# A change to a kernel

A Trainium2 kernel in raw Bass. Each change is traced through the code before it is run; then its result is given, and at the end why.

## The inputs

From the reference program:

~~~python
D_MODEL = 1024
BATCH = 1
SEQ = 1024
DEPTH = 1
DEC_BATCH = 8
DEC_SEQ = 1
PAST_LEN = 4096
PAGE_SIZE = 128
A_HEADS = 4
A_DH = 64
B_HEADS = 4
B_DH = 64
CMP_BLOCK = 64
SEL_BLOCK = 64
TOPK_BLOCKS = 16
WINDOW = 512
C_HEADS = 4
C_DK = 32
C_DV = 64
C_RANK = 16
GLA_TAU = 16.0
GLA_CHUNK = 64
M_HEADS = 4
M_DH = 64
N_BRANCH = 4
BRANCH_W = 256
N_GROUPS = 4
E_PER_GROUP = 4
N_EXPERTS = N_GROUPS * E_PER_GROUP
TOP_IN_GROUP = 2
D_EXPERT = 256
N_BUCKETS = 32
MAX_DIST = 128
QBLK = 128
EPS = 1e-6
BIG = 1e9
N_IN = sum(w for _, w in IN_LAYOUT)
kernel_name = 'hybrid_sb_nsa_gla_hmoe_step'
~~~

The reference program's inputs, by name, type and shape:

~~~text
x_prompt: float32 [1, 1024, 1024]
x_sample: float32 [8, 1, 1024]
mem_prompt: float32 [1, 256, 1024]
cache_sb_k: float32 [1, 320, 128, 4, 64]
cache_sb_v: float32 [1, 320, 128, 4, 64]
cache_nsa_cmp_k: float32 [1, 320, 128, 64]
cache_nsa_cmp_v: float32 [1, 320, 128, 64]
cache_nsa_sel_k: float32 [1, 320, 128, 64]
cache_nsa_sel_v: float32 [1, 320, 128, 64]
cache_nsa_win_k: float32 [1, 8, 512, 64]
cache_nsa_win_v: float32 [1, 8, 512, 64]
state_gla: float32 [1, 8, 4, 32, 64]
cache_mem_k: float32 [1, 8, 256, 4, 64]
cache_mem_v: float32 [1, 8, 256, 4, 64]
page_table: int32 [8, 32]
norm_mix_g: float32 [1, 1024]
norm_ffn_g: float32 [1, 1024]
norm_mem_g: float32 [1, 1024]
w_in: float32 [1, 1024, 6556]
gla_gate_up: float32 [1, 16, 128]
gla_gate_b: float32 [1, 128]
gla_norm_g: float32 [1, 64]
nsa_pe_k: float32 [1, 64, 64]
nsa_pe_v: float32 [1, 64, 64]
nsa_phi_k: float32 [1, 64, 64]
nsa_phi_v: float32 [1, 64, 64]
nsa_qn_g: float32 [1, 64]
nsa_kn_g: float32 [1, 3, 64]
mem_qn_g: float32 [1, 64]
mem_kn_g: float32 [1, 64]
w_mem_kv: float32 [1, 1024, 512]
w_branch: float32 [1, 4, 256, 1024]
w_out: float32 [1, 1024, 1024]
rel_bias: float32 [32, 4]
w_grp: float32 [1, 1024, 4]
b_grp: float32 [1, 4]
w_rt: float32 [1, 1024, 16]
b_rt: float32 [1, 16]
w_eg: float32 [1, 16, 1024, 256]
w_eu: float32 [1, 16, 1024, 256]
w_ed: float32 [1, 16, 256, 1024]
~~~

## The kernel

This version passes the check below. Parts that the changes do not touch are left out, as marked.

~~~python
import math
from contextlib import ExitStack
import numpy as np
import concourse.bass as bass
from concourse import mybir
F32 = mybir.dt.float32
F32R = mybir.dt.float32r
I32 = mybir.dt.int32
U32 = mybir.dt.uint32
ALU = mybir.AluOpType
ACT = mybir.ActivationFunctionType
AX = mybir.AxisListType
D = 1024
KD = D // 128
SEQ = 1024
NT = SEQ // 128
NB = 8
NCOL = SEQ + NB
# ... lines 19 to 22 left out
NP1 = 2460
CH = 492
NCH = NP1 // CH
# ... lines 26 to 45 left out
NEAR = 384
NSEL, NWIN = 33, 5
def shape_constants():
    p = np.arange(128)
    a, b = p[:, None], p[None, :]
    same = (a // 64) == (b // 64)
# ... lines 52 to 61 left out
    c["hcol"] = np.stack([p < 64, p >= 64], 1)
# ... lines 63 to 91 left out
    at, out, cols = {}, [], 0
    for name, v in c.items():
        v = np.broadcast_to(v, (128, v.shape[1])).astype(np.float32)
        at[name] = (cols, v.shape[1])
        cols += v.shape[1]
        out.append(v)
    return at, np.ascontiguousarray(np.concatenate(out, 1))
def distance_onehots():
    p = np.arange(128)
    parts = [onehot(np.arange(OHC) - 1023)]
    r = np.arange(NSEL)[:, None]
    parts.append(onehot(np.where(r < 32, PAST - 32 * p[None] - r, np.where(p[None] == 0, 0, -1))).reshape(33, -1))
    r = np.arange(NWIN)[:, None]
    parts.append(onehot(np.where(r < 4, 512 - 4 * p[None] - r, np.where(p[None] == 0, 0, -1))).reshape(33, -1))
    parts.append(onehot(PAST - 64 * np.arange(64) - 63))
    parts.append(onehot(255 - np.arange(NEAR)))
# ... lines 108 to 111 left out
class Chain:
# ... lines 113 to 121 left out
    def leave(self, trips, unrolled=1):
        assert self.n == self.per * unrolled, f"chain {self.sem}: {self.n} steps in the body"
# ... lines 124 to 126 left out
def build(nc, I, O, consts_at, C_d, OH_d, RO_d, stages):
    ctx = ExitStack()
    with ctx:
        ctx.enter_context(nc.allow_non_contiguous_dma(reason="small gains and biases"))
        def sb(name, shape, dt=F32):
            return ctx.enter_context(nc.sbuf_tensor(name, shape, dt))
# ... lines 133 to 140 left out
        hT_d = nc.dram_tensor("hT_scratch", [128, KD, SEQ], F32).ap()
        srow_h = nc.dram_tensor("sample_rows", [NB, RW], F32)
        srow_d = srow_h.ap()
        skew_d = nc.dram_tensor("near_bias", [128, 4, NEAR], F32)
# ... lines 145 to 149 left out
        def K(name, r=128):
            a, w = consts_at[name]
            return cst[0:r, a:a + w] if a < c_early else late[0:r, a - c_early:a - c_early + w]
        eps = sb("eps", [128, 1])
        one = sb("one", [128, 1])
# ... lines 155 to 159 left out
        pe_kv = sb("pe_kv", [64, 2, 64])
        phi_kv = sb("phi_kv", [64, 2, 64])
        pe_mean = sb("pe_mean", [64, 2])
        gate_up = sb("gate_up", [16, 128])
        gate_b = sb("gate_b", [1, 128])
        tab = sb("tab", [33, 4])
        TT = sb("TT", [128, 8, SEQ])
        OT = sb("OT", [128, 8, NCOL])
        kmT = sb("kmT", [64, 2, 16])
        hT_s = sb("hT_s", [128, KD, NB])
        idx_all = sb("page_rows", [128, 9 * NB], I32)
        small = sb("small", [128, SMALL])
        ksum = small[:, SMALL - 1024:].rearrange("p (b n d) -> p b n d", b=NB, n=2)
        first_stages = ctx.enter_context(ExitStack())
        def sb1(name, shape):
            return first_stages.enter_context(nc.sbuf_tensor(name, shape, F32))
        VA = sb1("VA", [128, NT, 256])
        VSt = sb1("VSt", [128, NT, 64])
# ... lines 178 to 184 stand in the diff
        xt = early[:, 0:1024]
        xn = early[:, 1024:2048]
        hTs = early[:, 2048:3072].rearrange("p (j t) -> p j t", j=KD)
        sqx = early[:, 3072:4096]
        late_w = c_late - c_early
        late = arena[:, 0:late_w]
        cursor, room = [0], [small]
        def tmp(*dims, r=128):
            n = int(np.prod(dims))
            v = room[0][0:r, cursor[0]:cursor[0] + n]
            cursor[0] += n
            assert cursor[0] <= SMALL, cursor[0]
            if len(dims) == 2:
                return v.rearrange("p (a b) -> p a b", a=dims[0])
            if len(dims) == 3:
                return v.rearrange("p (a b c) -> p a b c", a=dims[0], b=dims[1])
            return v
        P = tmp(NP1)
# ... lines 203 to 230 left out
        km8 = TT[0:8, 5, :].rearrange("p (a b) -> p a b", a=8)
        oh8 = TT[0:8, 6, :].rearrange("p (a b) -> p a b", a=8)
        S0s = TT[:, 4, 0:512].rearrange("p (a b) -> p a b", a=8)
        S1s = TT[:, 4, 512:1024].rearrange("p (a b) -> p a b", a=8)
        qTm = tmp(8, 8)
        PS = ctx.enter_context(nc.psum_tensor("PS", [128, 4096], F32))
        def bank(b, n=1):
            return PS[:, b * 512:(b + n) * 512]
# ... lines 239 to 255 left out
        x_first = [xt, OT[:, 4, 0:SEQ], OT[:, 5, 0:SEQ]]
# ... lines 257 to 261 left out
        stage1 = ExitStack()
        block = stage1.enter_context(nc.Block())
# ... lines 264 to 270 left out
        def _(sp_e):
# ... lines 272 to 287 left out
            load(TT[0:8, 6, :], C_d[0:8, c_late:c_late + 1024])
# ... lines 289 to 296 left out
            for n, (a, b) in enumerate((("nsa_pe_k", "nsa_phi_k"), ("nsa_pe_v", "nsa_phi_v"))):
# ... lines 298 to 358 left out
        def _(pool):
            def tile(i):
                for dst, src, w in ((VA, SBV, 256), (VSt, VS, 64), (VWt, VW, 64), (NGt, NG, 12)):
                    if dst is VA:
# ... lines 363 to 371 left out
        def _(act):
# ... lines 373 to 416 left out
            def tile(i, R, ahead=False):
# ... lines 418 to 435 left out
                if i is not None:
                    cols = bass.ds(i * 128, 128)
                    act.wait_ge(qn_tp, m + 1)
                    A(TT[:, 0:8, cols], bank(0, 2).rearrange("p (a b) -> p a b", a=8), ACT.Copy)
# ... lines 440 to 467 left out
                if i is not None:
# ... lines 469 to 478 left out
                    A(OT[:, 4:8, cols], bank(7).rearrange("p (a b) -> p a b", a=4), ACT.Copy).then_inc(ot_evac, 1)
                    if ahead:
                        evacuate(nx, 128, (4,))
                else:
                    act.wait_ge(ot_tp, 1)
                    A(OT[:, 4:6, SEQ:NCOL], bank(7)[:, 0:256].rearrange("p (a b) -> p a b", a=2)[:, :, 0:8],
# ... lines 485 to 495 left out
        def _(dve):
# ... lines 497 to 541 left out
            def tile(i, R, ahead=False):
# ... lines 543 to 556 left out
                def part(dst, src, r, n):
# ... lines 558 to 560 left out
                part(QNB, NQ, 0, 4)
                part(QNM, MQ, 4, 4)
                part(QNS, KS, 8, 1)
                chain(part(QNW, KW, 9, 1))
# ... lines 565 to 580 left out
                if i is not None:
# ... lines 582 to 585 left out
                    for h in range(4):
                        r = slice(32 * h, 32 * h + 32)
# ... lines 588 to 657 left out
        def _(pe):
# ... lines 659 to 678 left out
            def project(i, R, *halves):
                k, m = (2, 0) if i is None else (i + 3, i + 1)
                for h in halves:
# ... lines 682 to 695 left out
            def tile(i, R, ahead=False):
                k, m = (2, 0) if i is None else (i + 3, i + 1)
                def fill(*halves):
                    if ahead:
                        project(0 if i is None else i + 1, 128, *halves)
                pe.wait_ge(p_ready, m * NCH + NCH)
                TR(bank(6)[0:16, 0:R], P[0:R, GA:GA + 16], ident[0:R, 0:R]).then_inc(aT_tp, 1)
                if i is not None:
                    for n, c in enumerate((KC, VC)):
# ... lines 705 to 713 left out
                if i is not None:
                    pe.wait_ge(ot_evac, m)
                    for a, (src, c) in enumerate(((P, SBQ), (P, SBQ + 128), (P, SBK), (P, SBK + 128), (QN, 0),
# ... lines 717 to 780 left out
                        last = MM(bank(6)[0:8, 0:256], qTm[:, b, :], Sbs[b % 2], start=(b == 0), stop=(b == NB - 1))
                        if b < NB - 1:
                            last.then_inc(seT_done, 1)
                        if b + 2 < NB:
                            update(b + 2)
                        if b in (1, 3):
                            fill(4 + b // 2)
                    last.then_inc(oc_done, 1)
                    fill(6, 7)
                    pe.wait_ge(oc_ready, 1)
                    for a in range(2):
                        last = TR(bank(7)[:, a * 128:a * 128 + R], oCM[0:R, a * 128:(a + 1) * 128], ident[0:R, 0:R])
                    last.then_inc(ot_tp, 1)
                    fill(8, 9)
            project(None, NB, *range(2 * NCH))
            pe.wait_ge(c_in, CIN[0])
            tile(None, NB, ahead=True)
            with pe.Fori(0, NT - 1) as i:
                tile(i, 128, ahead=True)
# ... lines 800 to 811 stand in the diff
                return v.rearrange("p (a b c) -> p a b c", a=dims[0], b=dims[1])
            return v
# ... lines 814 to 843 stand in the diff
        pB = [tmp(1024) for _ in range(2)]
        pTB = [tmp(1024) for _ in range(2)]
        nmB = [tmp(1) for _ in range(2)]
        lB = tmp(2, 12)
        cB = tmp(2, 12)
        lcm, pcm, pcT = tmp(4, 16), tmp(4, 16), tmp(128, r=64)
        nmc = tmp(4)
        gB = tmp(NT, 12)
        oBs, oB2, oB3 = tmp(256), tmp(256), tmp(256)
        cursor[0] += 128
        idxf = tmp(NB)
        idx_pt = small[:, cursor[0]:cursor[0] + NB].bitcast(I32)
        idx_c = small[:, cursor[0] + NB:cursor[0] + NB + 9].bitcast(I32)
        cursor[0] += NB + 9
        assert cursor[0] <= SMALL - 1024
# ... lines 859 to 871 stand in the diff
                 "ch2P")
        S2 = {n: sem(n) for n in names}
        units = [(t, kb) for t in range(NT) for kb in range(t, -1, -1)]
        jobs = [(t, h, kind) for t in range(NT) for kind in (0, 1) for h in range(4)]
        zbank = lambda u: bank((0, 1, 5)[u % 3])
        def span(t, kind):
            n = t + 1 if kind == 0 else min(t + 1, 5)
            return t + 1 - n, n
        stage2 = ExitStack()
        block = stage2.enter_context(nc.Block())
        @block.sync
        def _(sy):
            sy.dma_start(late, C_d[:, c_early:c_late]).then_inc(S2["c2_in"], 16)
            sy.dma_start(OH2, OH_d[:, OH1W:]).then_inc(S2["oh2_in"], 16)
            sy.dma_start(OH1, OH_d[:, 0:OH1W]).then_inc(S2["oh_in"], 16)
            sy.dma_start(idx_c, RO_d).then_inc(S2["pt_in"], 16)
            for s in range(4):
                sy.dma_start(idx_pt[s:128:4, :], I["page_table"].rearrange("b j -> j b")).then_inc(S2["pt_in"], 16)
            sy.wait_ge(S2["near_ready"], 2)
            sy.dma_start(skew_d.ap(), near).then_inc(S2["skew_out"], 16)
            sy.wait_ge(S2["skew_out"], 16)
            sy.dma_start(BS[:, :, 768:1024], bass.AP(skew_d, 127, [[4 * NEAR - 1, 128], [NEAR, 4], [1, 256]]))\
              .then_inc(S2["skew_in"], 16)
        @block.gpsimd
        def _(pool):
            G = nc.gpsimd
            def cmp_gather(g):
                if 3 <= g < NCA or g >= NCA + 2:
                    pool.wait_ge(S2["cmp_half"], 5 * (g - (2 if g < NCA else 1)))
                G.indirect_dma_start(cmp_buf(g), None, cmp_caches[g % 2],
                                     bass.IndirectOffsetOnAxis(ap=idx_all.bitcast(U32)[:, 9 * (g // 2) + 8:9 * (g // 2) + 9], axis=0))\
                 .then_inc(cmp_sem(g), 16)
            def cmp_sum(g):
                x = cmp_buf(g)
                pool.wait_ge(cmp_sem(g), 16 * cmp_turn(g))
                for n, w in enumerate((1024, 512, 256, 128, 64)):
                    dst = x[:, 0:w] if w > 64 else ksum[:, g // 2, g % 2, :]
# ... lines 909 to 915 stand in the diff
            for t in range(NT):
                cols = slice(t * 128, t * 128 + 128)
                if t >= 2:
                    pool.wait_ge(S2["z_done"], sum(1 for u in units if u[0] <= t - 2))
                for a in range(2):
                    for hh in range(2):
                        r = slice(64 * hh, 64 * hh + 64)
                        last = G.tensor_scalar(QAbd[t % 2][r, a, hh, :], TT[r, a, cols], 0.125, None, ALU.mult)
                last.then_inc(S2["bdA"], 1)
                first = sum(CMP_AT[0:t])
                if CMP_AT[t]:
                    pool.wait_ge(S2["bdA"], t + 1)
                    pool.wait_ge(S2["idx_ready"], 1)
                    pool.wait_ge(S2["bias_ps"], 1)
                for g0 in range(first, first + CMP_AT[t], 2):
                    for g in (g0, g0 + 1):
                        cmp_gather(g)
                    for g in (g0, g0 + 1):
                        pool.wait_ge(cmp_sem(g), 16 * cmp_turn(g))
                    for g in (g0, g0 + 1):
                        cmp_sum(g)
            for t in range(NT):
                cols = slice(t * 128, t * 128 + 128)
# ... lines 939 to 954 stand in the diff
        @block.tensor
        def _(pe):
            MM, TR = nc.tensor.matmul, nc.tensor.transpose
            ident = K("ident")
            lookups = [(4 * j, OH1[:, 1856 - 64 * j:1984 - 64 * j]) for j in range(30)]
            lookups += [(120 + 4 * r, OH1[:, OHC + 128 * r:OHC + 128 * r + 128]) for r in range(NSEL - 1)]
            lookups += [(120 + 4 * (NSEL - 1 + r), OH2[:, 128 * r:128 * r + 128]) for r in range(NWIN + 1)]
            def biases(x):
                if x in (2, 4):
                    pe.wait_ge(S2["oh2_in"], 16)
                    if x == 4:
                        pe.wait_ge(S2["near_ready"], 1)
                    o = 128 + 128 * NWIN + 64
                    for n in range(2):
                        h = x - 2 + n
                        last = MM(bank(6 + n)[:, 0:NEAR], tab[:, h:h + 1].broadcast_to([33, 128]), OH2[:, o:o + NEAR], start=True, stop=True)
                    last.then_inc(S2["near_ps"], 1)
                if x == 6:
# ... lines 973 to 976 left out
                if x == 7:
                    pe.wait_ge(S2["oh_in"], 16)
                    o = 128 + 128 * NWIN
# ... lines 980 to 990 left out
                if x == 13:
                    pe.wait_ge(S2["kc_n"], 1)
                    TR(bank(7)[:, 128:144], kcr[:, :], ident[0:16, 0:16])
                    MM(bank(7)[0:64, 192:256], K("rep16", 16), kcs[:, :], start=True, stop=True).then_inc(S2["kc_tp"], 1)
            pe.wait_ge(S2["c2_in"], 16)
            for x in range(len(units) + 3):
                u = x - 1
                biases(x)
                if x < len(units):
                    t, kb = units[x]
                    z = zbank(x)
                    pe.wait_ge(S2["bdA"], t + 1)
                    if x >= 3:
                        pe.wait_ge(S2["a_ready"], x - 2)
                    for a in range(2):
                        last = MM(z[:, a * 256:a * 256 + 256], TT[:, 2 + a, kb * 128:kb * 128 + 128],
                                  QAbd[t % 2][:, a, :, :].rearrange("p a b -> p (a b)"), start=(a == 0), stop=False,
# ... lines 1008 to 1011 left out
                    last.then_inc(S2["z_done"], 1)
                v = u - 1
                if 0 <= v < len(units):
                    t, kb = units[v]
                    pe.wait_ge(S2["spA_ready"], v + 1)
                    last = MM(zbank(v), K("negtri"), spu[v % 2], start=False, stop=True, skip_group_check=True)
                    if kb < t:
                        pe.wait_ge(S2["R_ready"], v)
# ... lines 1020 to 1023 left out
                if 0 <= w:
                    t, kb = units[w]
                    pe.wait_ge(S2["a_ready"], w + 1)
                    if kb == t and t >= 2:
                        pe.wait_ge(S2["oAs_ready"], t - 1)
                    for h in range(4):
                        last = MM(bank(2 + t % 2)[:, h * 64:h * 64 + 64], au[w % 2][:, h * 128:h * 128 + 128],
                                  VA[:, kb, h * 64:h * 64 + 64], start=(kb == t and h == 0), stop=(kb == 0),
                                  skip_group_check=True)
                    last.then_inc(S2["av_done"], 1)
                    if kb == 0:
                        pe.wait_ge(S2["oAs_ready"], t + 1)
                        if t:
                            pe.wait_ge(S2["oA_evac"], t)
                        for a in range(2):
                            last = TR(bank(4)[:, a * 128:a * 128 + 128], oAs[:, a * 128:a * 128 + 128], ident)
                        last.then_inc(S2["oA_tp"], 1)
            pe.wait_ge(S2["oA_evac"], NT)
            pe.wait_ge(S2["kc_ready"], 1)
            for j in range(len(jobs) + 3):
# ... lines 1044 to 1056 stand in the diff
                    t, h, kind = jobs[v]
                    k0, n = span(t, kind)
                    pe.wait_ge(S2["p_ready2"], v + 1)
                    if v:
                        pe.wait_ge(S2["pt_evac"], v)
                    for b in range(n):
                        last = TR(bank(4, 2)[:, b * 128:b * 128 + 128], pB[v % 2][:, b * 128:b * 128 + 128], ident)
                    last.then_inc(S2["pt_tp"], 1)
                w = j - 3
                if 0 <= w < len(jobs):
                    t, h, kind = jobs[w]
                    k0, n = span(t, kind)
                    pe.wait_ge(S2["pt_evac"], w + 1)
                    if w % 8 == 0 and t:
                        pe.wait_ge(S2["o_read"], t)
                    vals = VSt if kind == 0 else VWt
                    o = bank(6)[:, (kind * 4 + h) * 64:(kind * 4 + h) * 64 + 64]
                    for b in range(n):
                        last = MM(o, pTB[w % 2][:, b * 128:b * 128 + 128], vals[:, k0 + b, :], start=(b == 0),
                                  stop=(b == n - 1))
                    last.then_inc(S2["o_done"], 1)
                t, step = j // 8, j % 8
                if t >= 1 and step == (4 if t < NT else 2):
                    pe.wait_ge(S2["oB_ready"], t)
                    if t < NT:
                        pe.wait_ge(S2["lc_ready"], t + 1)
                    for a in range(2):
                        last = TR(bank(7)[:, a * 128:a * 128 + 128], oBs[:, a * 128:a * 128 + 128], ident)
                    last.then_inc(S2["oB_tp"], 1)
                if t < NT and step == 3:
# ... lines 1087 to 1093 stand in the diff
                    if t:
                        pe.wait_ge(S2["oB_evac"], t)
                    TR(bank(7)[0:64, 64:192], pcm.rearrange("p a b -> p (a b)"), ident).then_inc(S2["pc_tp"], 1)
                if t < NT and step == 7:
                    pe.wait_ge(S2["pc_evac"], t + 1)
                    MM(bank(7)[:, 192:448], pcT, vcbd, start=True, stop=True).then_inc(S2["oc2_done"], 1)
        @block.scalar
        def _(act):
            A = nc.scalar.activation
            chain = Chain(act, S2["ch2A"])
            nc.scalar.preload_act_table_set("natural_log_exp_and_others")
            A(gB[:, :, :], NGt[:, :, :], ACT.Exp, scale=-1.0).then_inc(S2["gB_e"], 1)
            for u in range(len(units) + 2):
                if u == 10:
                    act.wait_ge(S2["kc_done"], 1)
                    chain(A(kn2j, bank(7)[0:16, 0:64], ACT.Square, accum_out=kn1[:, :]))
                    chain(A(kn2[:, :], kn1[:, :], ACT.Ln, bias=eps[0:16, :], scale=1.0 / 64))
                    A(kn2[:, :], kn2[:, :], ACT.Exp, scale=-0.5).then_inc(S2["kc_r"], 1)
                if u < len(units):
                    z, buf = zbank(u), zab[u % 2]
                    act.wait_ge(S2["z_done"], u + 1)
                    if u >= 2:
                        act.wait_ge(S2["spA_ready"], u - 1)
                    chain(A(buf, z, ACT.Abs))
                    chain(A(buf, buf, ACT.Exp, scale=-1.0))
                    A(buf, buf, ACT.Ln, bias=one[:, :]).then_inc(S2["l_ready"], 1)
                v = u - 1
                if 0 <= v < len(units):
                    act.wait_ge(S2["tri_done"], v + 1)
                    if v >= 2:
                        act.wait_ge(S2["av_done"], v - 1)
                    A(au[v % 2], zbank(v), ACT.Exp).then_inc(S2["a_ready"], 1)
                w = u - 2
                if 0 <= w and units[w][1] == 0:
                    t = units[w][0]
# ... lines 1129 to 1131 left out
            for j in range(len(jobs) + 3):
                v = j - 2
                if 0 <= v < len(jobs):
                    t, h, kind = jobs[v]
                    n = span(t, kind)[1]
# ... lines 1137 to 1140 left out
                if j < len(jobs):
                    t, h, kind = jobs[j]
                    k0, n = span(t, kind)
# ... lines 1144 to 1148 left out
                    A(pB[j % 2][:, 0:n * 128], sB[j % 2][:, 0:n * 128], ACT.Exp, bias=nmB[j % 2],
                      accum_out=lB[:, t % 2, 4 + kind * 4 + h:5 + kind * 4 + h]).then_inc(S2["p_ready2"], 1)
# ... lines 1151 to 1162 left out
        def _(dve):
# ... lines 1164 to 1174 left out
            dve.wait_ge(S2["gB_e"], 1)
            chain(V.tensor_scalar(gB[:, :, :], gB[:, :, :], 1.0, None, ALU.add))
            chain(V.reciprocal(gB[:, :, :], gB[:, :, :]))
            def biases(u):
                if u in (2, 4):
                    n = u // 2
                    dve.wait_ge(S2["near_ps"], n)
                    V.tensor_copy(near[:, u - 2:u, :], PS[:, 3072:4096].rearrange("p (h x) -> p h x", h=2)[:, :, 0:NEAR]).then_inc(S2["near_ready"], 1)
                if u == 7:
                    dve.wait_ge(S2["pm_done"], 1)
                    chain(V.tensor_copy(pe_mean[:, :], bank(7)[0:64, 0:2]))
                    for n in range(2):
                        last = V.tensor_scalar(kmT[:, n, :], kmT[:, n, :], pe_mean[:, n:n + 1], None, ALU.add)
                    last.then_inc(S2["km2_ready"], 1)
                if u == 11:
                    dve.wait_ge(S2["kc_r"], 1)
                    V.tensor_copy(kcs[:, :], bank(7)[0:16, 64:128])
                    chain(V.scalar_tensor_tensor(kcr[:, 0:64], bank(7)[0:16, 0:64], kn2[:, :], kn_cmp[0:16, :], ALU.mult, ALU.mult))
# ... lines 1193 to 1199 stand in the diff
                    dve.wait_ge(S2["bias_ps"], 1)
                    chain(V.tensor_copy(bc[:, :, :], bank(6)[:, 0:120].rearrange("p (a b) -> p a b", b=4)))
                    V.tensor_scalar(vc01[:, :, :], bc[:, :, :], -1e29, None, ALU.is_gt)
                    V.tensor_copy(bsel[:, :, :], bank(6)[:, 120:120 + 4 * NSEL].rearrange("p (a b) -> p a b", b=4))
                    V.tensor_copy(bwin[:, :, :], bank(6)[:, 120 + 4 * NSEL:120 + 4 * (NSEL + NWIN)].rearrange("p (a b) -> p a b", b=4))
                    V.tensor_copy(bcmp[0:4, :], bank(6)[0:4, 320:384]).then_inc(S2["bias_ready"], 1)
                if u == 18:
                    dve.wait_ge(S2["skew_in"], 16)
                    chain(V.tensor_copy(BS[:, :, 0:768], BS[:, :, 768:769].broadcast_to([128, 4, 768])))
                if u == 20:
                    chain(V.tensor_copy(WB[:, :, :], BS[:, :, 384:1024]))
                    chain(V.tensor_tensor(WB[:, :, 0:128], WB[:, :, 0:128], K("winneg")[:, None, :].broadcast_to([128, 4, 128]), ALU.add))
            dve.wait_ge(S2["c2_in"], 16)
            for u in range(len(units) + 2):
                biases(u)
                if u < len(units):
                    t, kb = units[u]
                    dve.wait_ge(S2["l_ready"], u + 1)
                    if u >= 2:
                        dve.wait_ge(S2["tri_done"], u - 1)
                    V.scalar_tensor_tensor(spu[u % 2], zbank(u), 0.0, zab[u % 2], ALU.max, ALU.add)\
                        .then_inc(S2["spA_ready"], 1)
                    dve.wait_ge(S2["spA_ready"], u + 1)
                    if kb == t:
                        V.tensor_copy(Rsum[u % 3], spu[u % 2]).then_inc(S2["R_ready"], 1)
                    else:
                        dve.wait_ge(S2["R_ready"], u)
                        V.tensor_tensor(Rsum[u % 3], Rsum[(u - 1) % 3], spu[u % 2], ALU.add).then_inc(S2["R_ready"], 1)
                w = u - 2
                if 0 <= w and units[w][1] == 0:
                    t = units[w][0]
                    dve.wait_ge(S2["av_done"], w + 1)
                    if t:
                        dve.wait_ge(S2["oA_tp"], t)
                    V.tensor_copy(oAs, bank(2 + t % 2)[:, 0:256]).then_inc(S2["oAs_ready"], 1)
# ... lines 1235 to 1237 left out
            for j in range(len(jobs) + 3):
                if j < len(jobs):
                    t, h, kind = jobs[j]
                    k0, n = span(t, kind)
# ... lines 1242 to 1244 left out
                    strip = BS[:, h, 1024 - n * 128:1024] if kind == 0 or t < 4 else WB[:, h, :]
# ... lines 1246 to 1263 left out
                    V.tensor_tensor(heads(oB3), heads(bank(7)[:, 192:448]), weight(0), ALU.mult).then_inc(S2["oc2_read"], 1)
                    dve.wait_ge(S2["o_read"], t)
                    chain(V.tensor_tensor(oBs, oBs, oB2, ALU.add))
                    dve.wait_ge(S2["oc2_read"], t)
                    V.tensor_tensor(oBs, oBs, oB3, ALU.add).then_inc(S2["oB_ready"], 1)
                if t < NT and step == 3:
                    dve.wait_ge(S2["lc_done"], t + 1)
                    if t:
                        dve.wait_ge(S2["pc_tp"], t)
                    j0 = 14 - 2 * t
                    chain(V.tensor_tensor(lcm, bank(7)[:, 0:64].rearrange("p (a b) -> p a b", a=4),
                                          bc[:, j0:j0 + 16, :].rearrange("p j h -> p h j"), ALU.add))
                    chain(V.tensor_reduce(nmc, lcm, AX.X, ALU.max))
                    V.tensor_tensor(lcm, lcm, nmc[:, :, None].broadcast_to([128, 4, 16]), ALU.subtract)\
                        .then_inc(S2["lc_ready"], 1)
                if t < NT and step == 4:
                    dve.wait_ge(S2["pc_exp"], t + 1)
                    j0 = 14 - 2 * t
                    chain(V.tensor_tensor(pcm, pcm, vc01[:, j0:j0 + 16, :].rearrange("p j h -> p h j"), ALU.mult))
# ... lines 1283 to 1289 stand in the diff
            n = int(np.prod(dims))
            v = tpool[0][0:r, tpool[1]:tpool[1] + n]
            tpool[1] += n
            assert tpool[1] <= 8 * SEQ, tpool[1]
            return v if len(dims) == 1 else v.rearrange("p (a b) -> p a b", a=dims[0])
        Ks = [big(NSEL, 64) for _ in range(NKR)]
        Vs = [big(NSEL, 64) for _ in range(NVR)]
        Vs += [Ks[b % NKR] for b in range(NVR, NB)]
        WV = [tt(NWIN, 64) for _ in range(NVR)]
        MV = [tt(2, 256) for _ in range(NVR)]
        WK = [tt(NWIN, 64) for _ in range(2)]
        MK = [tt(2, 256) for _ in range(2)]
        qrow = [tt(2, 256) for _ in range(2)]
        WV += WK + [qrow[1].rearrange("p a b -> p (a b)")[:, 0:NWIN * 64].rearrange("p (r d) -> p r d", d=64)]
        MV += MK + [qrow[0]]
        SC = tt(4 * NB, 40)
        SC4 = SC.rearrange("p (b h) r -> p b h r", b=NB)
        cursor[0] = 0
        prod = tmp(1280)
# ... lines 1309 to 1323 left out
        assert cursor[0] <= SMALL - 1024, cursor[0]
        KT = [VA[:, 2 * n:2 * n + 2, :].rearrange("p a b -> p (a b)") for n in range(4)]
# ... lines 1326 to 1338 left out
        stageS = ExitStack()
        block = stageS.enter_context(nc.Block())
# ... lines 1341 to 1380 left out
        def _(pool):
            G = nc.gpsimd
            for x in Ks + Vs[0:NVR]:
                G.memset(x[:, NR, :], 0.0)
            for x in WK + WV[0:NVR]:
                G.memset(x[:, 4, :], 0.0)
            G.memset(OT[:, 0:2, SEQ:NCOL], 0.0)
            G.memset(qpair, 0.0).then_inc(S3["zeroS"], 1)
            pool.wait_ge(S3["zeroS"], 1)
            def gather(dst, n, b, s):
                G.indirect_dma_start(dst[:, 0:NR, :].rearrange("p a b -> p (a b)"), None, sel_caches[n],
# ... lines 1392 to 1407 left out
        def _(pe):
# ... lines 1409 to 1487 left out
            for g in range(2):
# ... lines 1489 to 1491 left out
                four = [(b, slice(32 * (b % 4), 32 * (b % 4) + 4)) for b in range(4 * g, 4 * g + 4)]
# ... lines 1493 to 1495 left out
                for r in range(NSEL):
                    for b, at in four:
                        MM(o[at, :], SC[:, 4 * b:4 * b + 4, r], Vs[b][:, r, :], start=False, stop=False, skip_group_check=True)
                for r in range(NWIN):
                    for b, at in four:
                        MM(o[at, :], SC[:, 4 * b:4 * b + 4, 33 + r], WV[b][:, r, :], start=False, stop=(r == NWIN - 1),
# ... lines 1502 to 1513 left out
        def _(act):
# ... lines 1515 to 1529 left out
            for n in range(2):
                r = slice(64 * n, 64 * n + 64)
# ... lines 1532 to 1550 left out
            for g in range(2):
                act.wait_ge(S3["samT_done"], g + 1)
                turned_rows = bank((0, 3)[g])[:, 0:256].rearrange("p (n j x h) -> p n h j x", n=2, j=4, h=4)
                for hh in range(2):
                    r = slice(64 * hh, 64 * hh + 64)
                    for n, at in enumerate((2, 6)):
                        A(OT[r, at:at + 2, SEQ + 4 * g:SEQ + 4 * g + 4], turned_rows[r, n, hh::2, :, 0], ACT.Copy)
        @block.vector
        def _(dve):
# ... lines 1560 to 1562 left out
            def near_keys(b):
                dve.wait_ge(krow_in[b % 2], 16 * NKROW * (b // 2 + 1))
                qB, qM = (qrow[b % 2][:, a, :] for a in range(2))
                pr = prod.rearrange("p (h r d) -> p h r d", h=4, r=NWIN)
                for h in range(4):
                    last = V.tensor_tensor(pr[:, h], WK[b % 2], qB[:, None, h * 64:h * 64 + 64].broadcast_to([128, NWIN, 64]), ALU.mult)
# ... lines 1569 to 1576 left out
            def sel_keys(b):
                dve.wait_ge(S3["sel_scored"], b + 1)
                V.tensor_tensor(SC4[:, b, :, 0:NSEL], bank(7 * (b % 2))[:, 0:4 * NSEL].rearrange("p (r h) -> p h r", h=4),
# ... lines 1580 to 1606 left out
            V.tensor_tensor(by_blk(lcs), by_blk(lcs), nml8[:, :, None].broadcast_to([4, NB, 64]), ALU.subtract).then_inc(S3["lcS_ready"], 1)
# ... lines 1608 to 1637 left out
            for n, (a, c) in enumerate(segs):
# ... lines 1639 to 1650 left out
            for n, (a, c) in enumerate(segs):
                last = V.tensor_tensor(SC[:, :, a:c], SC[:, :, a:c],
                                       bank(7)[:, 192 + 32 * n:224 + 32 * n][:, :, None].broadcast_to([128, 32, c - a]), ALU.subtract)
            last.then_inc(S3["scS_ready"], 1)
            dve.wait_ge(S3["pS_ready"], 1)
            for n, (a, c) in enumerate(segs):
# ... lines 1657 to 1664 left out
            for n, (a, c) in enumerate(segs):
# ... lines 1666 to 1674 left out
        stageS.close()
        stage_over()
        first_stages.close()
        stage3 = ExitStack()
        def split_part(name, shape):
            return stage3.enter_context(nc.sbuf_tensor(name, shape, F32R))
        def sb3(name, shape):
            return stage3.enter_context(nc.sbuf_tensor(name, shape, F32))
        TC = NCOL // 3
        S0 = SEQ - 2 * TC
# ... lines 1685 to 1693 left out
        wout = TT[:, :, :]
        wout_d = I["w_out"][0].rearrange("(k p) n -> p k n", p=128)
        flatT = TT[:, :, :].rearrange("p a b -> p (a b)")
# ... lines 1697 to 1733 left out
        block = stage3.enter_context(nc.Block())
        @block.sync
        def _(sy):
            def load(w):
# ... lines 1738 to 1740 left out
                sy.dma_start(wgate[w % 2][:, :, :], W1_d[:, :, NP1 + n * D + j * 128:NP1 + n * D + j * 128 + 128]).then_inc(gate_in[w % 2], 16)
# ... lines 1742 to 1749 left out
            for n, (c, k0, k1) in enumerate(PARTS):
                cols = slice(c * TC, min(c * TC + TC, SEQ))
                sy.dma_start(hT[:, k0:k1, cols], hT_d[:, k0:k1, cols]).then_inc(hT_in[n], 16)
            queries(0)
            load(1)
            for n, name in enumerate(("strict3", "restart3", "blk128")):
# ... lines 1756 to 1770 left out
        def _(pool):
            G = nc.gpsimd
            def keys(g):
                if g >= 3:
                    pool.wait_ge(kA_used, g - 2)
                G.indirect_dma_start(kring[g % 3], None, sbk, bass.IndirectOffsetOnAxis(
                    ap=idx_all.bitcast(U32)[:, 9 * (g // 8) + g % 8:9 * (g // 8) + g % 8 + 1], axis=0)).then_inc(k_in[g % 3], 16)
            def values(g):
                if g >= 3:
                    pool.wait_ge(vA_used, g - 2)
                G.indirect_dma_start(vring[g % 3], None, sbv, bass.IndirectOffsetOnAxis(
# ... lines 1782 to 1784 left out
            for _, kind, g in sorted(order):
                (values if kind else keys)(g)
        @block.tensor
        def _(pe):
# ... lines 1789 to 1812 left out
            for u in range(NU):
# ... lines 1814 to 1822 left out
                cols = slice(c * TC, c * TC + TC)
                G, U = bank(u % 3)[:, 0:TC], bank(3 + u % 2)[:, 0:TC]
                for k in range(KD):
                    if u == 0 and k == 4:
                        pe.wait_ge(xlow_ready, 2)
                    MM(G, H[:, k, :], hTh[:, k, cols], start=(k == 0), stop=False)
                    MM(G, H[:, k, :], hTl[:, k, cols], start=False, stop=False)
                    MM(G, L[:, k, :], hTh[:, k, cols], start=False, stop=(k == KD - 1))
                if u >= 2:
                    pe.wait_ge(mrg_done, u - 1)
                for a in range(2):
                    last = MM(U, wbr[w % 2][:, a, :], OT[:, 2 * n + a, cols], start=(a == 0), stop=(a == 1))
# ... lines 1835 to 1853 left out
        def _(act):
# ... lines 1855 to 1861 left out
            for n, (c, k0, k1) in enumerate(PARTS):
                act.wait_ge(hT_in[n], 16 if c < 2 else 17)
                cols = slice(c * TC, c * TC + TC)
                nc.scalar.copy(hTh[:, k0:k1, cols], hT[:, k0:k1, cols]).then_inc(xhigh_ready, 1)
# ... lines 1866 to 1895 left out
        def _(dve):
            V = nc.vector
            chain = Chain(dve, chV3)
            V.tensor_copy(hT[:, :, SEQ:NCOL], hT_s[:, :, :]).then_inc(hT_in[3], 1)
            V.memset(bank(5, 2), 0.0).then_inc(ps_zero, 1)
            def weights_low(w):
                dve.wait_ge(whigh_ready, w + 1)
                V.tensor_tensor(wlow[w % 2][:, :, :], wgate[w % 2][:, :, :], f32(whigh[w % 2][:, :, :]), ALU.subtract).then_inc(wlow_ready, 1)
# ... lines 1904 to 1919 left out
            def suffix(i):
# ... lines 1921 to 1925 left out
                V.tensor_tensor(z, z, Csuf, ALU.subtract).then_inc(suf_ready, 1)
            def weights(i):
                dve.wait_ge(suf_ready, i + 1)
                dve.wait_ge(X_done, i + 1)
                V.tensor_tensor(by_row3(zAs[i % 2]), by_row3(zAs[i % 2]), bank(7)[:, 0:8][:, :, None].broadcast_to([128, 8, 32]), ALU.subtract).then_inc(w_ready, 1)
# ... lines 1931 to 1936 left out
            for n, (c, k0, k1) in enumerate(PARTS):
                cols = slice(c * TC, c * TC + TC)
                dve.wait_ge(xhigh_ready, n + 1)
                V.tensor_tensor(hTl[:, k0:k1, cols], hT[:, k0:k1, cols], f32(hTh[:, k0:k1, cols]), ALU.subtract).then_inc(xlow_ready, 1)
            dve.wait_ge(xlow_ready, 4)
            later = 0
            for u in range(NU):
                w, c = u // 3, u % 3
                j, n = w // 4, w % 4
                U = bank(3 + u % 2)[:, 0:TC]
# ... lines 1947 to 1972 left out
            V.tensor_tensor(mT[:, :, SEQ:NCOL], mT[:, :, SEQ:NCOL], sg0s[:, :, :], ALU.add)
        stage3.close()
        stage_over()
        arena = sb("arena_last", [128, KD * NP1])
        NTS = NT + 1
        x2 = arena[:, 0:NTS * D].rearrange("p (t n) -> p t n", t=NTS)
        a4 = NTS * D
        cw = arena[:, a4:a4 + 2 * NTS].rearrange("p (c t) -> p c t", c=2)
        a4 += 2 * NTS
        posI = arena[:, a4:a4 + 2 * NTS].bitcast(I32)
        a4 += 2 * NTS
        slotI = arena[:, a4:a4 + 2 * NSLOT].bitcast(I32).rearrange("p (s n) -> p s n", n=2)
        a4 += 2 * NSLOT
        assert a4 <= KD * NP1 - SMALL
        tT = OT
        cursor[0], room[0] = 0, arena[:, KD * NP1 - SMALL:KD * NP1]
# ... lines 1989 to 2004 left out
        before = tmp(128)
# ... lines 2006 to 2017 left out
        rowA = TT[:, :, :].rearrange("p a b -> p (a b)")[:, 0:2 * NTS * 128].rearrange("p (n r) -> p n r", r=128)
# ... lines 2019 to 2024 left out
        C_ = lambda t: slice(t * 128, t * 128 + R_(t))
        stage4 = ExitStack()
        block = stage4.enter_context(nc.Block())
# ... lines 2028 to 2052 left out
        def _(pe):
            MM, TR = nc.tensor.matmul, nc.tensor.transpose
            ident = K("ident")
            def project(t):
# ... lines 2057 to 2059 left out
                halves = [(half, k) for k in range(KD) for half in range(2)] if t == 0 else [(half, k) for half in range(2) for k in range(KD)]
                for half, k in halves:
# ... lines 2062 to 2112 left out
        def _(dve):
# ... lines 2114 to 2150 left out
            V.tensor_tensor(e4, grp, wide(gmx), ALU.subtract).then_inc(S4["ex_in"], 1)
# ... lines 2152 to 2156 left out
            V.tensor_tensor(ee, le, wide(m1), ALU.subtract).then_inc(S4["ex2_in"], 1)
# ... lines 2158 to 2162 left out
            for n, o in enumerate((o1, o2)):
# ... lines 2164 to 2179 left out
            chain(V.tensor_tensor(base, csum, nsl, ALU.subtract))
# ... lines 2181 to 2192 left out
            chain(V.tensor_tensor(tokB, reach[:, :, 0:NSLOT], reach[:, :, 1:NSLOT + 1], ALU.subtract))
# ... lines 2194 to 2208 left out
            for n, o in enumerate((o1, o2)):
# ... lines 2210 to 2221 left out
        stage4.close()
        stage_over()
        flatTT = TT[:, :, :].rearrange("p a b -> p (a b)")
        flatOT = OT[:, :, :].rearrange("p a b -> p (a b)")
        spare_at = KD * NP1 - SMALL
        weg = [flatTT[:, n * 2048:n * 2048 + 2048].rearrange("p (k f) -> p k f", k=KD) for n in range(NBUF)]
        weu = [arena[:, spare_at + n * 2048:spare_at + n * 2048 + 2048].rearrange("p (k f) -> p k f", k=KD) for n in range(NBUF)]
# ... lines 2229 to 2250 left out
        assert NSLOT % NBUF == 0 and NBUF == 4
        stage5 = ExitStack()
        block = stage5.enter_context(nc.Block())
        @block.sync
        def _(sy):
            dst = slots_d.rearrange("(s p) d -> p s d", p=128)
            with sy.Fori(0, NQ5) as q:
                for n, at in enumerate((q * 4, q * 4 + 1, q * 4 + 2, q * 4 + 3)):
# ... lines 2259 to 2266 left out
        def _(pool):
            G = nc.gpsimd
# ... lines 2269 to 2274 left out
            def gather(dst, src, idx, s, limit=None):
                skip = {} if limit is None else dict(bounds_check=limit, oob_is_err=False)
                G.indirect_dma_start(dst, None, src, bass.IndirectOffsetOnAxis(ap=idx.bitcast(U32), axis=0), **skip).then_inc(s, 16)
            def slot(q, n, first=False):
# ... lines 2279 to 2281 left out
                G.tensor_copy(idx5[n][:, None, :], slotI[:, bass.ds(q * 4 + n, 1), :]).then_inc(S5["idx_set"], 1)
# ... lines 2283 to 2304 left out
        def _(pe):
# ... lines 2306 to 2318 left out
            def up(s, q, n, first=False):
# ... lines 2320 to 2323 left out
                for m, w in enumerate((weg, weu)):
# ... lines 2325 to 2431 left out
        stage5.close()
# ... lines 2433 to 2438 left out
OUTPUTS = [(1, SEQ, D), (NB, 1, D), (1, 1, SEQ, 4, 64), (1, 1, SEQ, 4, 64), (1, 1, SEQ, 64), (1, 1, SEQ, 64),
           (1, 1, SEQ, 64), (1, 1, SEQ, 64), (1, 1, 512, 64), (1, 1, 512, 64), (1, 1, 4, 32, 64),
           (1, 1, MEM, 4, 64), (1, 1, MEM, 4, 64), (1, NB, 1, 4, 64), (1, NB, 1, 4, 64), (1, NB, 1, 64),
           (1, NB, 1, 64), (1, NB, 1, 64), (1, NB, 1, 64), (1, NB, 512, 64), (1, NB, 512, 64), (1, NB, 4, 32, 64)]
def kernel(**inputs):
# ... lines 2444 to 2446 left out
    at, table = shape_constants()
    arrays = {n: np.ascontiguousarray(inputs[n]) for n in INPUTS}
    arrays.update(shape_table=table, distance_table=distance_onehots(), row_table=row_offsets())
    aps = {n: nc.dram_tensor("in_" + n, a.shape, mybir.dt.from_np(a.dtype), kind="ExternalInput").ap()
           for n, a in arrays.items()}
    outs = [nc.dram_tensor(f"out_{i}", s, F32, kind="ExternalOutput").ap() for i, s in enumerate(OUTPUTS)]
# ... lines 2453 to 2455 left out
~~~

## The check

Each version is built for the chip and then run in the instruction-level simulator with its race detector on. The run must end, and the outputs must be finite and agree with the reference within bounds. A version can fail by a data race, a semaphore race, a deadlock, NaN or inf, wrong values, a read of memory that it has not written, or a refusal by the build. The simulator fills memory that was never written with NaN and refuses most reads of bytes that still belong to an earlier tile. The race detector takes semaphore waits and drains, with what follows from them, as order. Queue order serves between TensorE's matmuls and transposes, except in the row-tile case below; on another engine it does not order a compute instruction's write after an earlier compute instruction's read, whatever the distance. It also counts as data races, when nothing orders them, two engines on one PSUM bank and 32-partition quadrant, reads included; two matmuls from different row tiles of one tiling mode into one bank and quadrant; and two Pool instructions in which different Q7 cores both read or both write the same 16 partitions, the cores being counted from each operand's start partition. A wait on an engine's compute instruction covers its earlier compute instructions. Most reads of SBUF or PSUM bytes last written under another tensor's name are refused, padding included.

## Change 1, to the kernel above

~~~diff
--- before.py
+++ after.py
@@ -178,7 +178,8 @@
         VWt = sb1("VWt", [128, NT, 64])
         KWt = sb1("KWt", [128, NT, 64])
         NGt = sb1("NGt", [128, NT, 12])
-        arena = sb1("arena", [128, KD * NP1])
+        projection_weights = first_stages.enter_context(ExitStack())
+        arena = projection_weights.enter_context(nc.sbuf_tensor("arena", [128, KD * NP1], F32))
         W1 = arena[:, :].rearrange("p (j n) -> p j n", j=KD)
         wmem = TT[:, 0:4, :].rearrange("p a b -> p (a b)").rearrange("p (j n) -> p j n", j=KD)
         early = OT[:, 0:4, :].rearrange("p a b -> p (a b)")
@@ -800,12 +801,19 @@
             tile(NT - 1, 128)
         stage1.close()
         stage_over()
-        acur = [late_w]
+        projection_weights.close()
+        bias_cols = (NSEL + NWIN) * 4 + 64
+        kept = sb1("kept", [128, late_w + bias_cols])
+        late = kept[:, 0:late_w]
+        attention = first_stages.enter_context(ExitStack())
+        def sb2(stack, name, shape, dt=F32):
+            return stack.enter_context(nc.sbuf_tensor(name, shape, dt))
+        acur, area = [late_w], [kept]
         def big(*dims, r=128):
             n = int(np.prod(dims))
-            v = arena[0:r, acur[0]:acur[0] + n]
+            v = area[0][0:r, acur[0]:acur[0] + n]
             acur[0] += n
-            assert acur[0] <= KD * NP1, acur[0]
+            assert acur[0] <= area[0].shape[1], acur[0]
             if len(dims) == 2:
                 return v.rearrange("p (a b) -> p a b", a=dims[0])
             if len(dims) == 3:
@@ -814,30 +822,34 @@
         bsel = big(NSEL, 4)
         bwin = big(NWIN, 4)
         bcmp = big(64)
-        keep = acur[0]
+        acur[0], area[0] = 0, sb2(attention, "prompt_biases", [128, 4 * SEQ + 4 * 640 + 2 * 120 + 128 + 64 + 256 + 66 + 256])
         BS = big(4, SEQ)
         WB = big(4, 640)
         bc = big(30, 4)
         vc01 = big(30, 4)
-        kcT = big(16)
         kcr = big(128, r=16)
         kcs = big(64, r=16)
         vcbd = big(256, r=64)
         kn1, kn2 = big(1, r=16), big(1, r=16)
         kn2j = big(64, r=16)
         ind_col = K("ind2", 64)[:, 0:1]
-        after_bias = acur[0]
+        oAs = big(256)
+        q_split = [sb2(attention, f"q_split{n}", [128, 2, 2, 128], F32R) for n in range(2)]
+        kc_split = sb2(attention, "kc_split", [128, 2, 16], F32R)
+        breaking = ExitStack()
+        acur[0], area[0] = 0, sb2(breaking, "stick_breaking", [128, 128 + 128 * NWIN + 64 + NEAR + 4 * NEAR + 2 * 512 + 9 * 512])
         OH1W = OHC + 128 * (NSEL - 1)
         OH2 = big(128 + 128 * NWIN + 64 + NEAR, r=33)
         near = big(4, NEAR)
         QAbd = [big(2, 2, 128) for _ in range(2)]
-        QBbd = [big(2, 2, 128) for _ in range(2)]
-        ring_at = acur[0]
         zab = [big(512) for _ in range(2)]
         spu = [big(512) for _ in range(2)]
         Rsum = [big(512) for _ in range(3)]
         au = [big(512) for _ in range(2)]
-        oAs = big(256)
+        breaking.close()
+        k_high, k_low = (sb2(attention, f"k_{n}", [128, 2, SEQ], F32R) for n in ("high", "low"))
+        last_pages = sb2(attention, "last_pages", [128, 2048])
+        f32v = lambda v: v.bitcast(F32)
         cursor[0] = 0
         OH1 = small[0:33, 0:OH1W]
         sB = [tmp(1024) for _ in range(2)]
@@ -859,13 +871,13 @@
         cring = [small[:, 2048 * n:2048 * n + 2048] for n in range(3)]
         cmp_caches = [I[n][0].rearrange("n (s r) d -> (n s) (r d)", r=32) for n in ("cache_nsa_cmp_k", "cache_nsa_cmp_v")]
         NCA = 8
-        late_ring = [arena[:, ring_at + 2048 * n:ring_at + 2048 * n + 2048] for n in range(2)]
+        late_ring = [last_pages[:, :], VA[:, :, :].rearrange("p a b -> p (a b)")]
         cmp_buf = lambda g: cring[g % 3] if g < NCA else late_ring[g % 2]
         cmp_in = [sem(f"cmp_in{n}") for n in range(5)]
         cmp_sem = lambda g: cmp_in[g % 3] if g < NCA else cmp_in[3 + g % 2]
         cmp_turn = lambda g: g // 3 + 1 if g < NCA else (g - NCA) // 2 + 1
         names = ("pt_in", "idx_ready", "cmp_half", "c2_in", "oh_in", "oh2_in", "near_ps", "near_ready", "skew_out", "skew_in", "bias_ps", "bias_used", "bias_ready", "pm_done", "pm_ready", "km2_ready", "kc_done",
-                 "kc_sq", "kc_r", "kc_n", "kc_tp", "kc_ready", "bd_zero", "bdA", "bdB", "z_done", "l_ready", "spA_ready",
+                 "kc_sq", "kc_r", "kc_n", "kc_tp", "kc_ready", "bd_zero", "bdA", "bdB", "q_high", "k_high", "z_done", "l_ready", "spA_ready",
                  "tri_done", "a_ready", "R_ready", "av_done", "oAs_ready", "oA_tp", "oA_evac", "sc_done",
                  "s_ready", "p_ready2", "pt_tp", "pt_evac", "o_done", "gB_e", "gB_ready", "lc_done", "lc_ready",
                  "pc_exp", "pc_ready", "pc_tp", "pc_evac", "oc2_done", "oB_ready", "o_read", "oc2_read", "oB_tp", "oB_evac", "ch2A", "ch2V",
@@ -909,7 +921,7 @@
                     G.tensor_tensor(dst, x[:, 0:w], x[:, w:2 * w], ALU.add).then_inc(S2["cmp_half"], 1)
                     pool.wait_ge(S2["cmp_half"], 5 * g + n + 1)
             CMP_AT = (0, 0, 0, 0, 0, 0, 4, 4)
-            for b in QAbd + QBbd:
+            for b in QAbd:
                 last = G.memset(b[:, :, :, :], 0.0)
             last.then_inc(S2["bd_zero"], 1)
             pool.wait_ge(S2["bd_zero"], 1)
@@ -939,16 +951,22 @@
                 if t >= 2:
                     pool.wait_ge(S2["sc_done"], 8 * (t - 1))
                     pool.wait_ge(S2["lc_done"], t - 1)
-                for a in range(2):
-                    for hh in range(2):
-                        r = slice(64 * hh, 64 * hh + 64)
-                        last = G.tensor_copy(QBbd[t % 2][r, a, hh, :], TT[r, 4 + a, cols])
-                last.then_inc(S2["bdB"], 1)
+                halves = [slice(64 * hh, 64 * hh + 64) for hh in range(2)]
+                for hh, r in enumerate(halves):
+                    G.tensor_copy(q_split[t % 2][r, :, hh, :], TT[r, 4:6, cols]).then_inc(S2["q_high"], 1)
+                pool.wait_ge(S2["q_high"], 2 * (t + 1))
+                for hh, r in enumerate(halves):
+                    G.tensor_tensor(q_split[t % 2][halves[1 - hh], :, hh, :], TT[r, 4:6, cols], f32v(q_split[t % 2][r, :, hh, :]),
+                                    ALU.subtract).then_inc(S2["bdB"], 1)
+                    pool.wait_ge(S2["bdB"], 3 * t + hh + 1)
+                if t == 0:
+                    pool.wait_ge(S2["av_done"], len(units))
+                    pool.wait_ge(S2["R_ready"], len(units))
+                G.tensor_copy(k_high[:, :, cols], TT[:, 6:8, cols]).then_inc(S2["k_high"], 1)
+                pool.wait_ge(S2["k_high"], t + 1)
+                G.tensor_tensor(k_low[:, :, cols], TT[:, 6:8, cols], f32v(k_high[:, :, cols]), ALU.subtract).then_inc(S2["bdB"], 1)
+                pool.wait_ge(S2["bdB"], 3 * (t + 1))
                 if t:
-                    pool.wait_ge(S2["bdB"], t + 1)
-                    if t == 1:
-                        pool.wait_ge(S2["av_done"], len(units))
-                        pool.wait_ge(S2["R_ready"], len(units))
                     for g in range(NCA + t if t > 1 else NCA, NCA + t + 1):
                         cmp_gather(g)
                         cmp_sum(g)
@@ -1044,13 +1062,14 @@
                 if j < len(jobs):
                     t, h, kind = jobs[j]
                     k0, n = span(t, kind)
-                    pe.wait_ge(S2["bdB"], t + 1)
+                    pe.wait_ge(S2["bdB"], 3 * (t + 1))
                     if j >= 2:
                         pe.wait_ge(S2["s_ready"], j - 1)
                     for c in range(0, n * 128, 512):
                         w = min(512, n * 128 - c)
-                        last = MM(bank(2 * (j % 2), 2)[:, c:c + w], QBbd[t % 2][:, h // 2, h % 2, :],
-                                  TT[:, 6 + kind, k0 * 128 + c:k0 * 128 + c + w], start=True, stop=True)
+                        for part, ks in enumerate((k_high, k_low)):
+                            last = MM(bank(2 * (j % 2), 2)[:, c:c + w], q_split[t % 2][:, h // 2, h % 2, :],
+                                      ks[:, kind, k0 * 128 + c:k0 * 128 + c + w], start=(part == 0), stop=(part == 1))
                     last.then_inc(S2["sc_done"], 1)
                 v = j - 2
                 if 0 <= v < len(jobs):
@@ -1087,7 +1106,9 @@
                     if t:
                         pe.wait_ge(S2["oc2_read"], t)
                     for h in range(4):
-                        last = MM(bank(7)[:, h * 16:h * 16 + 16], QBbd[t % 2][:, h // 2, h % 2, :], kcT, start=True, stop=True)
+                        for part in range(2):
+                            last = MM(bank(7)[:, h * 16:h * 16 + 16], q_split[t % 2][:, h // 2, h % 2, :], kc_split[:, part, :],
+                                      start=(part == 0), stop=(part == 1))
                     last.then_inc(S2["lc_done"], 1)
                 if t < NT and step == 5:
                     pe.wait_ge(S2["pc_ready"], t + 1)
@@ -1193,7 +1214,8 @@
                     V.tensor_copy(kcr[:, 64:128], kcr[:, 0:64]).then_inc(S2["kc_n"], 1)
                 if u == 14:
                     dve.wait_ge(S2["kc_tp"], 1)
-                    V.tensor_copy(kcT[:, :], bank(7)[:, 128:144])
+                    chain(V.tensor_copy(kc_split[:, 0, :], bank(7)[:, 128:144]))
+                    V.tensor_tensor(kc_split[:, 1, :], bank(7)[:, 128:144], f32v(kc_split[:, 0, :]), ALU.subtract)
                     V.tensor_tensor(vcbd.rearrange("p (a b) -> p a b", a=4), bank(7)[0:64, None, 192:256].broadcast_to([64, 4, 64]),
                                     K("cbd", 64).rearrange("p (a b) -> p a b", a=4), ALU.mult).then_inc(S2["kc_ready"], 1)
                 if u == 16:
@@ -1283,7 +1305,8 @@
                     V.tensor_reduce(lB[:, t % 2, 0:4], pcm, AX.X, ALU.add).then_inc(S2["pc_ready"], 1)
         stage2.close()
         stage_over()
-        acur[0] = keep
+        attention.close()
+        acur[0], area[0] = 0, sb1("sample_pages", [128, KD * NP1 - late_w - bias_cols])
         NR, NKR, NVR, NKT = 32, 3, 5, 5
         tpool = [TT[:, :, :].rearrange("p a b -> p (a b)"), 0]
         def tt(*dims, r=128):
~~~

### Trace

1. Hunks in order.
- H1: `arena` moves under `projection_weights`, same shape.
- H2: `arena` is freed after stage 1. New `kept` [128, late_w+216]. `late` is rebound and `big` cuts from `area[0]`.
- H3: new tensors `prompt_biases`, `q_split` ×2 and `kc_split` (F32R), and `stick_breaking`, which is closed at once. `k_high`, `k_low` (F32R) and `last_pages` are allocated afterwards. `kcT` and `QBbd` go.
- H4: `late_ring` becomes `last_pages` and `VA`. New semaphores `q_high`, `k_high`.
- H5: the `QBbd` memset is dropped.
- H6: Pool splits q and k into high and low parts. `bdB` counts 3 per tile. The `av_done`/`R_ready` waits move to t == 0.
- H7, H8: PE waits `bdB` ≥ 3(t+1) and issues two matmuls per group, banks 0–3 and 7.
- H9: DVE writes both parts of `kc_split`.
- H10: `attention` closes and `sample_pages` replaces the rest of `arena`.

2. Cuts against sizes, in columns.
- `kept` tail: 132+20+64 = 216 = (33+5)·4+64.
- `prompt_biases`: 4096+2560+240+128+64+256+2+64+256 = 7666, declared 7666.
- `stick_breaking`: 1216+1536+1024+9·512 = 8384, declared 8384.
- No assert fires.
- `kept` plus `sample_pages` is 19680 columns, the old `arena` size.

3. Stage-2 space against the freed 19680 columns. While `stick_breaking` is open: late_w+216+7666+1024+32+8384 = late_w+17322. After its close: 8938+4096+2048 = late_w+15082. late_w comes from lines left out, so the total cannot be formed. The old layout held late_w+216+7426+8384+1024+256 = late_w+17306 inside `arena`, so growth is 16 columns plus padding. `K` reads `late` as a variable of `build`, so it sees the rebound `kept` slice, which `sy.dma_start(late, ...)` fills under `c2_in`.

4. Do `k_high`, `k_low` and `last_pages` overwrite live `stick_breaking` bytes? Their 6144 columns take the freed start: `OH2` 0–1215, `near` to 2751, `QAbd` to 3775, `zab` to 4799, `spu` to 5823, and part of `Rsum[0]`. Pool first writes them after `av_done` ≥ 36 and `R_ready` ≥ 36.
- PE reads of `OH2`, `QAbd`, `spu`, `Rsum` precede the last `av_done` matmul.
- DVE accesses precede `R_ready` 36.
- ACT's `zab` writes are covered through `l_ready`.
- The DMA read of `near` is covered by `skew_out`, then `skew_in`, which DVE waits on at u == 18.
- Pool's own `QAbd` writes are covered through `bdA` and `z_done`.

Every later read follows a write under the new name: `k_high[:, :, cols]` for tiles ≤ t, and a gather filling all 2048 columns of `last_pages`. The overlap is ordered.

5. `VA` as a gather buffer. Odd g ≥ 9 land there. PE's last `VA` read is in the unit that raises `av_done` to 36, waited on at t = 0, and g = 8, 9 are issued at t = 1. The lines that write `KT` in `VA` later are left out.

6. Semaphore counts on Pool.
- t = 0: `q_high` 1, 2, wait 2. `bdB` 1, wait 1, then 2, wait 2. `k_high` 1. `bdB` 3, wait 3.
- t = 3: `q_high` wait 8, `bdB` waits 10, 11, 12.
- t = 7: waits 16, then 22, 23, 24.

PE waits 3(t+1), at most 24, and every increment comes from one engine with a wait after it. Reuse of `q_split[t % 2]` keeps `sc_done` ≥ 8(t−1) and `lc_done` ≥ t−1. At t = 0 `av_done` needs only `bdA` and `bias_ps`, which the first loop handled, so no cycle forms.

7. Removed memset. Per tile the copies write rows r of column block hh, and the subtracts write rows `halves[1-hh]` of the same block. All four half-blocks are written before PE reads. The removed memsets carried no wait of their own, and `bd_zero` rides on the last `QAbd` memset.

8. Arithmetic. The stationary operand for head (a, hh) holds q_high in one half and q_low in the other. The old zero-padded form used both hh against the same `TT[:, 6+kind]`, so keys stand duplicated in both halves, as `kcr[:, 64:128]` copying `kcr[:, 0:64]` also shows for `kcT`. The contraction gives (q_high+q_low)·k_high, and the second matmul adds (q_high+q_low)·k_low. In bank 7, head h starts and stops before head h+1 starts. The Trainium skill, "PSUM — Partial Sum Buffer", states that a first matmul clears bits and leaves data, so finished heads and columns 192:448 survive. Values hold.

9. Legality of the float32r operands. Pool touches SBUF only. Both SBUF inputs of each subtract start on the same partition (0 or 64), and only the output starts elsewhere. The DVE subtract has one PSUM input, after a `chain`. Matmul operands are both F32R, with N ≤ 512. Whether a Pool instruction may write float32r, or write from another start partition than it reads, the Trainium skill does not say. This stays open.

10. Neighbours on Pool, with cores counted from each operand's start partition.
- Copy hh = 0 reads `TT` 0–63 and writes `q_split` 0–63. Copy hh = 1 uses 64–127. They are unordered but share no partitions.
- Subtract hh = 0 reads 0–63 with cores 0–3, as copy 0 did, and writes 64–127 starting at 64, as copy 1 did. Waits separate all of these anyway.
- After `bdB` ≥ 3t+2, the `k_high` copy reads `TT` 0–127 from start 0, so cores 4–7 read partitions 64–127. Subtract hh = 1 read those with cores 0–3, and the wait orders the pair.
- `k_low` follows the `k_high` wait, and the `bdB` ≥ 3(t+1) wait now runs at every t, t = 0 included.

11. Loop boundaries on Pool. At t ≥ 1 `cmp_sum` ends on `pool.wait_ge(S2["cmp_half"], 5*g+n+1)`, so the next tile's half-height copies follow in order. Entering t = 0, the first loop ends with `cmp_sum(7)` and the same wait. The Trainium skill, "GPSIMD Engine Reference", warns that consecutive Pool instructions are no barrier between cores. Each cross-half read here, `f32v(q_split[r, :, hh, :])`, sits behind `q_high` ≥ 2(t+1).

12. `kc_split` readiness. `kc_ready` is raised by the `vcbd` instruction, which follows the added subtract on DVE, and a wait on it covers earlier DVE instructions. PE waits `kc_ready` before the jobs loop. The added bank 7 read is DVE's, inside the same `kc_tp` to `kc_ready` window as the old copy.

13. Weighing. No fault follows from the printed lines. The open risks are, first, a build refusal of Pool's float32r or partition-shifted writes (step 9), then the 16-column growth (step 3). The riskiest new access is the `k_high` write over `OH2` and `near`, closed by `pool.wait_ge(S2["av_done"], len(units))` with the `R_ready` wait. The forecast is a pass, with refusal as the next most likely outcome.

Verdict before the run: it passes the check (chance of passing: 62 in 100).

### Result

The version passed the check. It also gave the right result on a Trainium2 chip.

## Why change 1 passed

A near version failed with a data race:

~~~text
RaceCondition: Serialization hazard (Pool instruction with Q7 core 4 reading SBUF partitions 64-79 then Pool instruction with Q7 core 0 reading SBUF partitions 64-79): the earlier instruction is Pool instruction #134 and engine Pool is only synchronized with Pool instructions through #133 when the current instruction issues; two Q7 cores both reading, or both writing, the same 16 SBUF partitions at the same time can corrupt data and hang the Pool engine (seen on trn2 hardware). Make the Pool engine wait for the earlier instruction's completion before it issues the current one.
Earlier instruction:
[cut]
~~~

From that version to this one:

~~~diff
--- before.py
+++ after.py
@@ -966,6 +966,6 @@
                 pool.wait_ge(S2["k_high"], t + 1)
                 G.tensor_tensor(k_low[:, :, cols], TT[:, 6:8, cols], f32v(k_high[:, :, cols]), ALU.subtract).then_inc(S2["bdB"], 1)
+                pool.wait_ge(S2["bdB"], 3 * (t + 1))
                 if t:
-                    pool.wait_ge(S2["bdB"], 3 * (t + 1))
                     for g in range(NCA + t if t > 1 else NCA, NCA + t + 1):
                         cmp_gather(g)
~~~

The easiest place to break is the Pool boundary from t = 0 to t = 1. The deciding rule comes from the check and the message: two unordered Pool instructions must not read the same 16 partitions from different Q7 cores, with cores counted from the operand's start partition.

The `k_low` subtract reads `TT[:, 6:8, cols]` from partition 0, so core 4 reads 64-79. At t = 1 the copy with hh = 1 reads `TT[r, 4:6, cols]` from partition 64, so core 0 reads 64-79. No `cmp_sum` runs at t = 0, and the `t >= 2` waits are skipped at t = 1. Only `pool.wait_ge(S2["bdB"], 3 * (t + 1))`, value 3, separates the two.

The near version kept that wait under `if t:`. Its message fits: core 4, then core 0, synchronized through #133. Likely #133 is the `k_high` copy and #134 the `k_low` subtract. The kernel before the change also waited only under `if t:`, but it issued only half-height copies at t = 0.

The near version on a chip: not run.

The trace in hindsight. Step 10 decided it, noting that the `bdB` wait covers t = 0, but it never named the t = 1 copy that wait guards. Step 13 ranked another access riskiest.

Step 6, "`av_done` needs only `bdA` and `bias_ps`", is false: PE also waits on `c2_in`, `oh2_in`, `near_ready`, `a_ready` and others, and Pool waits on `bias_ps` rather than raising it. Step 11, "cross-half read", is false: the read takes the rows `r` the copy wrote; the write crosses.

Step 4 guessed the placement and rested on left-out `Rsum` reads. Step 8 inferred duplicated keys. The build and chip run settle step 9's float32r and shifted writes and step 3's space.

To carry over. When a change mixes full-height Pool instructions with ones starting at partition 64, check that a wait or an explicit drain separates each such pair in which different Q7 cores both read, or both write, the same 16 partitions, across loop trips too. Look hardest at the first trip, where waits under `if t:` or `t >= 2` are skipped.
